# A change to a kernel

A Trainium2 kernel in Tile. Each change is traced through the code before it is run; then its result is given, and at the end why.

## The inputs

From the reference program:

~~~python
D_MODEL = 2048
BATCH = 1
SEQ = 256
DEPTH = 1
D_MIX = D_MODEL
REC_HEADS = 8
REC_DK = 128
REC_DV = 128
REC_WIDTH = REC_HEADS * REC_DV
REC_CHUNK = 64
ATT_HEADS = 8
ATT_DH = 128
ATT_KV_HEADS = 2
ATT_GROUP = ATT_HEADS // ATT_KV_HEADS
ATT_WIDTH = ATT_HEADS * ATT_DH
IDX_HEADS = 8
IDX_DIM = 64
TOPK_MAX = 256
Q_BLOCK = 128
N_GROUPS = 4
EXPERTS_PER_GROUP = 8
N_EXPERTS = N_GROUPS * EXPERTS_PER_GROUP
TOPK_IN_GROUP = 2
D_EXPERT = 512
EPS = 1e-6
IN_WIDTHS = (REC_HEADS * REC_DK,
             REC_HEADS * REC_DK,
             REC_WIDTH,
             REC_WIDTH,
             ATT_WIDTH,
             ATT_KV_HEADS * ATT_DH,
             ATT_KV_HEADS * ATT_DH,
             IDX_HEADS * IDX_DIM,
             IDX_DIM,
             IDX_HEADS)
IN_COLS = sum(IN_WIDTHS)
kernel_name = 'hymba_hgrn2_dsa_hmoe_adaln'
_drawn_inputs = setup_inputs
def setup_inputs(seed: int = 0) -> dict:
    key = jax.random.key(seed)
    ks = jax.random.split(key, 20)
    f32 = jnp.float32
    nrm = lambda k, shape, s: jax.random.normal(k, shape, f32) * s
    return {
        'x': nrm(ks[0], (BATCH, SEQ, D_MODEL), 1.0),
        'c': nrm(ks[1], (BATCH, D_MODEL), 1.0),
        'w_ada': nrm(ks[2], (DEPTH, D_MODEL, 6 * D_MODEL), 0.5 * D_MODEL ** -0.5),
        'b_ada': nrm(ks[3], (DEPTH, 6 * D_MODEL), 0.02),
        'g_norm_mix': 1.0 + nrm(ks[4], (DEPTH, D_MODEL), 0.02),
        'w_in': nrm(ks[5], (DEPTH, D_MODEL, IN_COLS), D_MODEL ** -0.5),
        'lb_logits': nrm(ks[6], (DEPTH + 1, REC_HEADS * REC_DK), 0.5),
        'g_rec_out': 1.0 + nrm(ks[7], (DEPTH, REC_WIDTH), 0.02),
        'g_att_out': 1.0 + nrm(ks[8], (DEPTH, ATT_WIDTH), 0.02),
        'w_out': nrm(ks[9], (DEPTH, D_MIX, D_MODEL), D_MIX ** -0.5),
        'g_norm_ffn': 1.0 + nrm(ks[10], (DEPTH, D_MODEL), 0.02),
        'w_router_group': nrm(ks[11], (DEPTH, D_MODEL, N_GROUPS), D_MODEL ** -0.5),
        'b_router_group': nrm(ks[12], (DEPTH, N_GROUPS), 0.01),
        'w_router_expert': nrm(ks[13], (DEPTH, D_MODEL, N_EXPERTS), D_MODEL ** -0.5),
        'b_router_expert': nrm(ks[14], (DEPTH, N_EXPERTS), 0.01),
        'w_expert_gate': nrm(ks[15], (DEPTH, N_EXPERTS, D_MODEL, D_EXPERT), D_MODEL ** -0.5),
        'w_expert_up': nrm(ks[16], (DEPTH, N_EXPERTS, D_MODEL, D_EXPERT), D_MODEL ** -0.5),
        'w_expert_down': nrm(ks[17], (DEPTH, N_EXPERTS, D_EXPERT, D_MODEL), D_EXPERT ** -0.5),
        'g_final': 1.0 + nrm(ks[18], (D_MODEL,), 0.02),
    }
def setup_inputs(seed=0):
    import zlib
    import numpy as np
    out = dict(_drawn_inputs(seed))
    spreads = {}
    factors = {'g_norm_mix': 2.772,
     'lb_logits': 5.966,
     'g_rec_out': 7.045,
     'g_att_out': 8.0,
     'g_norm_ffn': 4.498,
     'b_router_group': 8.0,
     'b_router_expert': 6.576,
     'g_final': 2.847}
    for name, (base, spread) in spreads.items():
        noise = np.random.default_rng([zlib.crc32(name.encode()), seed]).standard_normal(out[name].shape)
        drawn = base * np.exp(spread * noise) if base else spread * noise
        out[name] = __import__('jax').numpy.asarray(drawn.astype(out[name].dtype))
    for name, factor in factors.items():
        out[name] = (out[name] * factor).astype(out[name].dtype)
    return out
~~~

## The kernel

This version passes the check below. Parts that the changes do not touch are left out, as marked.

~~~python
from contextlib import ExitStack
import concourse.bass as bass
import concourse.tile as tile
from concourse import mybir
from concourse.bass import ds
from concourse._compat import with_exitstack
F32 = mybir.dt.float32
F32R = mybir.dt.float32r
I32 = mybir.dt.int32
AF = mybir.ActivationFunctionType
ALU = mybir.AluOpType
AX = mybir.AxisListType
PSUM = bass.MemoryType.PSUM
P = 128
D = 2048
S = 256
KD = D // P
IN_COLS = 6216
NE = 32
FE = 512
SLOTS = 64
CAP = SLOTS
# ... lines 23 to 30 stand in the diff
ENG_A = ("EE", "DE", "DE", "DE")
# ... lines 32 to 44 stand in the diff
def bcast(ap, shape):
    return ap.to_broadcast(list(shape))
@with_exitstack
def layer_kernel(ctx: ExitStack, tc: tile.TileContext, x, c, w_ada, b_ada, g_norm_mix, w_in, lb_logits,
# ... lines 49 to 64 left out
    cst = ctx.enter_context(tc.tile_pool(name="cst", bufs=1))
    jp = cst.tile([P, P], F32, name="jp")
    POOL.iota(jp, pattern=[[1, P]], base=0, channel_multiplier=-1, allow_small_or_imprecise_dtypes=True)
    pidx = cst.tile([P, 1], F32, name="pidx")
    POOL.iota(pidx, pattern=[[0, 1]], base=0, channel_multiplier=1, allow_small_or_imprecise_dtypes=True)
    ident = cst.tile([P, P], F32, name="ident")
    DVE.tensor_scalar(ident, jp, 0.0, None, op0=ALU.is_equal)
    later = jp
    DVE.tensor_scalar(later, jp, 0.0, None, op0=ALU.is_gt)
    first4 = cst.tile([P, P], F32, name="first4")
# ... lines 75 to 81 stand in the diff
    for q in range(4):
        DVE.memset(sel4[32 * q:32 * q + 1, q:q + 1], 1.0)
    ones = cst.tile([P, P], F32, name="ones")
    DVE.memset(ones, 1.0)
    iota_s = cst.tile([P, SLOTS], F32, name="iota_s")
    POOL.memset(iota_s, -2.0)
    POOL.iota(iota_s[:, :CAP], pattern=[[1, CAP]], base=0, channel_multiplier=0, allow_small_or_imprecise_dtypes=True)
    w4 = cst.tile([P, 4], F32, name="w4")
    POOL.iota(w4, pattern=[[-1, 4]], base=4, channel_multiplier=0, allow_small_or_imprecise_dtypes=True)
    w32 = cst.tile([P, NE], F32, name="w32")
    POOL.iota(w32, pattern=[[-1, NE]], base=NE, channel_multiplier=0, allow_small_or_imprecise_dtypes=True)
    mhalf = cst.tile([P, 8], F32, name="mhalf")
# ... lines 94 to 98 left out
    ring = ctx.enter_context(tc.tile_pool(name="ring", bufs=1))
    mixa = ctx.enter_context(tc.tile_pool(name="mixa", bufs=1))
    free = [(ring, f"w{i}") for i in range(NR)]
    loads = []
    ready = {}
    def load(key, src):
        loads.append((key, src))
    def pump(most=99):
        while loads and free and most:
            most -= 1
            key, src = loads.pop(0)
            pool, tag = free.pop(0)
            t = pool.tile([P, D], F32, name=tag, tag=tag)
# ... lines 112 to 118 left out
            ready[key] = v, (pool, tag)
    def take(key):
        if key not in ready:
            pump()
        return ready[key][0]
    def drop(key):
        free.append(ready.pop(key)[1])
        pump()
    def ada_load(key, vec, k0, nk, c0, ncol):
        load(key, ada_pk[:, k0:k0 + nk, vec * D + c0:vec * D + c0 + ncol])
    SH1, SC1, GT1, SH2, SC2, GT2 = range(6)
# ... lines 130 to 132 left out
    def unit(key, src, **kw):
        load(key, src)
        for half in range(2):
            units.append(dict(key=key, half=half, **kw))
    def event(*ev):
        events.setdefault(max(len(units) - 1 - NSP + EV_LAG, 0), []).append(ev)
# ... lines 139 to 141 left out
    def w_unit(g, kq, first, last):
        unit(("w", g, kq), in_kp[:, 4 * kq:4 * kq + 4, g * 512:g * 512 + 512], kind="w", g=g, kq=kq, first=first,
             last=last)
    pairs = [(b_, q) for b_ in range(1, 4) for q in range(4)]
    def pair_load():
        b_, q = pairs.pop(0)
# ... lines 148 to 150 left out
    for i, (g, kq) in enumerate([(g, 0) for g in order] + [(g, 1) for g in order[:AHEAD]]):
        w_unit(g, kq, True, True)
        if i in PAIRS:
            pair_load()
    rows = [(v, k) for vs in ROW_ORDER for k in range(KD) for v in vs]
    def row_load():
        v, k = rows.pop(0)
        if k == 0 and v in (GT1, GT2):
            load(("bias", v), b_ada[:, v * D:v * D + D])
        ada_load((v, k), v, k, 1, 0, D)
        return v, k
    def row_event():
        event("u", *row_load())
    n_b = 0
    for i, g in enumerate(order):
        if not i:
            unit(("ikw",), in_kp[:, :, 6144:6216], kind="k")
        kqs = (2, 3) if i < AHEAD else (1, 2, 3)
        for kq in kqs:
            w_unit(g, kq, kq == kqs[0], kq == 3)
            for _ in range(ROWS_B[n_b]):
                row_event()
            n_b += 1
    for part in (1, 0):
        for n in range(4):
            if not part and n % 2 == 0:
                load(("x", n // 2), x_rows[:, :, 512 * n:512 * n + 1024])
            for kq in (2 * part, 2 * part + 1):
                unit(("o", n, kq), out_kp[:, 4 * kq:4 * kq + 4, 512 * n:512 * n + 512], kind="o", n=n, kq=kq,
# ... lines 180 to 186 stand in the diff
    for e0 in range(0, NE, 2):
        if e0 == NE - 2:
            load(("gf",), g_final.rearrange("(o d) -> o d", o=1))
        for e in (e0, e0 + 1):
            for kq in range(4):
                load(("gate", e, kq), gate_pk[e, :, kq])
                load(("up", e, kq), up_pk[e, :, kq])
        if e0 < NE - 2:
            for f in range(4):
                for e in (e0, e0 + 1):
                    load(("down", e, f), down_kp[e, :, f:f + 1, :])
            continue
        for n in range(4):
            for f in range(2 if n == 3 else 1):
                for e in (e0, e0 + 1):
                    d = down_kp[e, :, :, 512 * n:512 * n + 512]
                    load(("down", e, n, f), d[:, 2 * f:2 * f + 2] if n == 3 else d)
    pre_x, mix_x, low_x, top_x, hgr_x, ps_x = (ExitStack() for _ in range(6))
    big = pre_x.enter_context(tc.tile_pool(name="big", bufs=1))
    psA = ps_x.enter_context(tc.tile_pool(name="psA", bufs=1, space=PSUM))
    mix = mix_x.enter_context(tc.tile_pool(name="mix", bufs=1))
    hgr = hgr_x.enter_context(tc.tile_pool(name="hgr", bufs=1))
    acc2 = hgr.tile([P, D], F32, name="acc2")
    hl1 = low_x.enter_context(tc.tile_pool(name="hl1", bufs=1))
    hl0 = top_x.enter_context(tc.tile_pool(name="hl0", bufs=1))
    X = [[pool.tile([P, 4, S], F32R, name=f"{nm}{j}") for nm in ("hi", "lo")]
         for j, pool in enumerate((hl0, hl1, big, big))]
# ... lines 214 to 219 left out
    for g in (0, 1):
        t2 = mixa.tile([P, D], F32, name=f"TT{g}", tag=f"TT{g}")
        t2s.append(t2)
        T += [t2[:, 0:1024], t2[:, 1024:2048]]
# ... lines 224 to 229 stand in the diff
    pump(2)
    SP.dma_start(small[0:16], g_norm_mix[0].rearrange("(k p) -> k p", p=P))
    SP.dma_start(small[16:32], lb_logits.rearrange("l (k p) -> (l k) p", p=P))
    SP.dma_start(small[32:40], g_rec_out[0].rearrange("(k p) -> k p", p=P))
    SP.dma_start(small[40:48], g_att_out[0].rearrange("(k p) -> k p", p=P))
    SP.dma_start(small[48:80], b_ada[0, 0:2 * D].rearrange("(k p) -> k p", p=P))
# ... lines 236 to 239 left out
    bc2 = big.tile([P, 3, KD], F32, name="bc2")
    def pj():
        return psA.tile([P, 512], F32, name="pj", tag="pj", bufs=4)
    m_tags = [f"m{i}" for i in range(4)]
    def mx(name="mx"):
        m_tags.append(m_tags.pop(0))
        return psA.tile([P, 512], F32, name=name, tag=m_tags[-1], bufs=1)
    def hold(name):
        return psA.tile([P, 512], F32, name=name, tag=m_tags[0], bufs=1), m_tags.pop(0)
    cact = cst.tile([P, KD], F32, name="cact")
    ACT.activation(cact, cin, AF.Silu)
    crep = cst.tile([P, KD, 32], F32, name="crep")
    DVE.tensor_copy(crep, bcast(cact[:, :, None], [P, KD, 32]))
    cols = big.tile([P, 80], F32, name="cols")
    g1c, grec, gatt = cols[:, 0:16], cols[:, 32:40], cols[:, 40:48]
    bsh1, bsc1 = cols[:, 48:64], cols[:, 64:80]
    lbc = big.tile([P, 3, 8], F32, name="lbc")
    def vectors():
        t = mx()
# ... lines 259 to 268 left out
    ssq = big.tile([P, 2, 2], F32, name="ssq")
    rst = big.tile([P, 2], F32, name="rst")
    def normed():
# ... lines 272 to 275 left out
        rsqrt(rst, rst, 1.0 / D)
# ... lines 277 to 279 left out
        for k2 in range(8):
            t = mx()
            tv = t.rearrange("p (a b) -> p a b", b=S)
# ... lines 283 to 287 left out
            if k2 % 2:
                ACT.activation(lo2, tv, AF.Copy)
            else:
                DVE.tensor_copy(lo2, tv)
    A1 = big.tile([P, 2, KD], F32, name="A1")
    def halves(src, h_, l_):
        ACT.activation(h_, src, AF.Copy)
        DVE.tensor_tensor(l_, src, h_, op=ALU.subtract)
    def accumulate(ac, wt, k, on_dve):
        ck = cact[:, k:k + 1]
        if on_dve:
            DVE.scalar_tensor_tensor(ac, wt, ck, ac, op0=ALU.mult, op1=ALU.add)
        else:
            ACT.activation(wt, wt, AF.Copy, scale=ck)
            POOL.tensor_tensor(ac, ac, wt, op=ALU.add)
    def product(out_, quad, k, wt, first, last):
        PE.matmul(out_[32 * quad:32 * quad + 32], crep[:, k, :], wt, start=first, stop=last, skip_group_check=True,
                  tile_position=(0, 32 * quad))
    held, accs = {}, {}
    def gem(b_, q):
        for v in (SC1, SH1):
            eng = ENG_A[b_][v == SH1]
            if not q:
                if eng == "E":
                    held[v] = hold("ev")
                else:
                    j = 1024 * (b_ % 2) + 512 * (v == SH1)
                    accs[v] = acc2[:, j:j + 512]
                    DVE.memset(accs[v], 0.0)
            wt = take((v, b_, q))
            for r in range(4):
                k = 4 * q + r
                if eng == "E":
                    product(held[v][0], k % 4, k, wt[:, r, :], k < 4, k >= 12)
                else:
                    accumulate(accs[v], wt[:, r, :], k, eng == "D")
            drop((v, b_, q))
            if q == 3 and eng == "E":
# ... lines 326 to 332 stand in the diff
            vec_, rhs = accs[(SC1, SH1)[v]], first4[:, 0:1] if ENG_A[b_][v] == "E" else ones[:, 0:1]
            for j in range(4):
                PE.matmul(t[:, 4 * v + j:4 * v + j + 1], vec_[:, j * P:j * P + P], rhs, start=True, stop=True)
        s4 = slice(4 * b_, 4 * b_ + 4)
# ... lines 337 to 341 left out
        for k2 in range(2):
# ... lines 343 to 347 left out
            s2 = slice(2 * k2, 2 * k2 + 2)
            halves(x2, X[b_][0][:, s2], X[b_][1][:, s2])
    xor_i = big.tile([P, 32], I32, name="xor_i")
    col_i = big.tile([P, 32], I32, name="col_i")
    lmask = big.tile([P, 5, 32], I32, name="lmask")
    dmask = big.tile([P, 32], F32, name="dmask")
    gt_f = big.tile([P, 32], F32, name="gt_f")
    lo_f = big.tile([P, 32], F32, name="lo_f")
    cm = big.tile([P, P], F32, name="cm")
# ... lines 357 to 368 left out
    P_ = {}
    def open_att():
        top_x.close()
        att = top_x.enter_context(tc.tile_pool(name="att", bufs=1))
        P_.update(hgr=hgr, att=att, sc=[att.tile([P, P * (m + 1)], F32, name=f"sc{m}") for m in range(2)],
                  ik=att.tile([P, S], F32, name="ik"), iwc=att.tile([P, 2, 8], F32, name="iwc"),
                 iwr=att.tile([P, S], F32, name="iwr"))
# ... lines 376 to 381 left out
    def cut(src, i):
        n = src.shape[1] * src.shape[2]
        wh, wl = (big.tile([P, 1024], F32R, name=nm, tag=nm, bufs=NSP)[:, :n].rearrange("p (a b) -> p a b", b=src.shape[2])
                  for nm in ("wh", "wl"))
        ACT.activation(wh, src, AF.Copy)
# ... lines 387 to 390 left out
    def three_fm(bk, k, wh, wl, js, start, stop):
        for j in js:
            o, c_ = bk[j // 2][:, S * (j % 2):S * (j % 2) + S], slice(j * P, j * P + P)
            PE.matmul(o, wh[:, c_], hi(k), start=bool(start and j % 2 == 0), stop=False, skip_group_check=True)
            PE.matmul(o, wh[:, c_], lo(k), start=False, stop=False, skip_group_check=True)
            PE.matmul(o, wl[:, c_], hi(k), start=False, stop=bool(stop), skip_group_check=True)
    def three(ps, k, m, wh, wl, start, stop):
        ms = slice(m * P, m * P + P)
        PE.matmul(ps, hi(k)[:, ms], wh, start=bool(start), stop=False, skip_group_check=True)
        PE.matmul(ps, hi(k)[:, ms], wl, start=False, stop=False, skip_group_check=True)
        PE.matmul(ps, lo(k)[:, ms], wh, start=False, stop=bool(stop), skip_group_check=True)
    def index_keys(t):
        ACT.activation(P_["iwr"][64:72], t[64:72, :S], AF.Copy, scale=8 ** -0.5)
        DVE.tensor_copy(P_["ik"][0:64], t[0:64, :S])
    def index_shift():
        ik, iwr, iwc = (P_[n] for n in ("ik", "iwr", "iwc"))
        t = mx()
        PE.matmul(t[64:128, :S], ident[0:64, 0:64], ik[0:64, :], start=True, stop=True)
        for m in range(2):
            PE.transpose(t[:, 256 + 8 * m:264 + 8 * m], iwr[64:72, m * P:m * P + P], ident[64:72, 64:72])
        DVE.tensor_copy(ik[64:128], t[64:128, :S])
        DVE.tensor_copy(iwc, t[:, 256:272].rearrange("p (m h) -> p m h", h=8))
    def indexer(m):
        att, sc, ik, iwc = (P_[n] for n in ("att", "sc", "ik", "iwc"))
        nk = P * (m + 1)
        for c4 in range(2):
            ts = [mx(), mx()]
            for c2 in range(2):
                for j in range(2):
                    pj_ = slice(64 * j, 64 * j + 64)
                    PE.matmul(ts[j][:, S * c2:S * c2 + nk], iq[pj_, 2 * c4 + c2, m * P:m * P + P], ik[pj_, :nk],
                              start=True, stop=True, tile_position=(64 * j, 0))
            for j in range(2):
                rel = att.tile([P, 2, S], F32, name="rel", tag="ex", bufs=2)
                tv = ts[j].rearrange("p (a b) -> p a b", b=S)[:, :, :nk]
# ... lines 426 to 434 left out
        dg = slice(m * P, m * P + P)
# ... lines 436 to 444 left out
    def attention():
# ... lines 446 to 448 left out
        def logits(u):
# ... lines 450 to 455 left out
            t = mx()
            for j in range(2):
                h = 2 * p + j
                PE.matmul(t[:, S * j:S * j + nk], aq(h)[:, m * P:m * P + P], akT[:, h // 4, :nk],
                          start=True, stop=True)
            tv = t.rearrange("p (a b) -> p a b", b=S)[:, :, :nk]
            e = ex[u] = att.tile([P, 2, S], F32, name="ex", tag="ex", bufs=2)
# ... lines 463 to 470 left out
        def turn(u):
            m, p = u
            t = mx()
# ... lines 474 to 478 left out
            if m:
                ACT.activation(q, tv, AF.Copy)
            else:
                ACT.activation(q[:, :, 0, :], tv[:, :, 0, :], AF.Copy)
        def pv(u):
            m, p = u
            t = mx()
# ... lines 486 to 492 left out
        def tail(m):
# ... lines 494 to 504 left out
            for g in range(2):
                t = mx()
# ... lines 507 to 514 left out
        for i in range(n + 4):
            if 0 <= i - 4 < n:
                pv(units[i - 4])
                if (i - 4) % 4 == 3:
                    tails.append(tail((i - 4) // 4))
# ... lines 520 to 524 left out
            if tails and next(tails[0], 0) == 0:
                tails.pop(0)
# ... lines 527 to 529 left out
    AX2 = [f_[:, :, P:S] for f_ in fea[0:2]]
    def hgrn(hf):
# ... lines 532 to 540 left out
        ks = hgr.tile([P, 4, S], F32, name="ks", tag="ks", bufs=1)
        qp = hgr.tile([P, 4, S], F32, name="qp", tag="qp", bufs=1)
        tot = hgr.tile([P, 1024], F32, name="tot", tag="tot", bufs=1)
        comb = hgr.tile([P, 8, 32], F32, name="comb", tag="comb", bufs=1)
        ACT.activation(ks, f, AF.Copy, bias=1.0, scale=-1.0)
        DVE.tensor_tensor(qp, q, f, op=ALU.mult)
        yield
        def blocks(qq):
            t = mx()
# ... lines 550 to 561 left out
        for i in range(8):
# ... lines 563 to 565 left out
            elif h == 32:
                for w in range(4):
                    pw = slice(32 * w, 32 * w + 32)
                    ACT.activation(AT[hf][pw, :, pw], comb[pw], AF.Copy, scale=P ** -0.5)
                t = mx()
# ... lines 571 to 577 left out
                for w in (0, 2):
                    ACT.activation(AT[hf][32 * w:32 * w + 32, :, 32 * w + 32:32 * w + 64],
                                   tv[32 * w:32 * w + 32], AF.Copy, scale=P ** -0.5)
            elif h == 64:
                t = mx()
# ... lines 583 to 588 left out
                ACT.activation(AT[hf][0:64, :, 64:128], tv[0:64], AF.Copy, scale=P ** -0.5)
            else:
                t = mx()
                tv = t.rearrange("p (a b) -> p a b", b=P)
                for j in range(4):
                    PE.matmul(tv[:, j, :], ks[:, j, 0:P], qp[:, j, P:S], start=True, stop=True)
                ACT.activation(AX2[hf], tv, AF.Copy, scale=P ** -0.5)
# ... lines 596 to 619 left out
    def hgrn_out(hf, m):
        hgr = P_["hgr"]
        ri, rg = tok[4 + hf], tok[6 + hf]
        t = mx()
# ... lines 624 to 639 left out
        t = mx()
# ... lines 641 to 648 left out
    def job(name, gen, *needs):
        jobs.append((name, gen, needs))
# ... lines 651 to 661 left out
    A2 = cst.tile([P, 2, KD], F32, name="A2c")
    vec = {}
    def columns(v, gs):
        t = mx()
        for r in range(4):
            PE.matmul(t[:, 4 * r:4 * r + 4], gs.rearrange("s (p r) -> s r p", r=4)[:, r, :], sel4, start=True,
                      stop=True)
        j = int(v == SH2)
        DVE.tensor_tensor(A2[:, j].rearrange("p (n r) -> p n r", r=4), t[:, :KD].rearrange("p (r n) -> p n r", r=4),
                          bc2[:, j].rearrange("p (n r) -> p n r", r=4), op=ALU.add)
        if v == SC2:
            DVE.scalar_tensor_tensor(A2[:, 0], A2[:, 0], 1.0, bc2[:, 2], op0=ALU.add, op1=ALU.mult)
        wa = wrA if v == SC2 else wr
        DVE.tensor_tensor(wa, wr, bcast(A2[:, j, :, None], [P, KD, 36]), op=ALU.mult)
        if v == SH2:
# ... lines 677 to 684 stand in the diff
    def vector_end(v):
# ... lines 686 to 693 stand in the diff
        bank_, tag = held.pop(v)
# ... lines 695 to 707 stand in the diff
        DVE.tensor_copy(cb, t[:, 0:36])
    wrA = cst.tile([P, KD, 36], F32, name="wrA")
    cb = cst.tile([P, 36], F32, name="cb")
    adds = []
    def add(n):
        for v, k, h, ac, first in adds[:n]:
            sl = slice(1024 * h, 1024 * h + 1024)
            wt, ah = take((v, k))[:, 0, sl], ac[:, sl]
            if first:
                DVE.tensor_scalar(ah, wt, cact[:, k:k + 1], None, op0=ALU.mult)
            else:
                DVE.scalar_tensor_tensor(ah, wt, cact[:, k:k + 1], ah, op0=ALU.mult, op1=ALU.add)
            if h:
# ... lines 721 to 743 stand in the diff
            if v in (GT1, GT2):
                br = take(("bias", v))
                for q in range(4):
                    PE.matmul(held[v][0][32 * q:32 * q + 32], ones[0:1, 0:32], br[0:1, 512 * q:512 * q + 512],
                              start=True, stop=False, skip_group_check=True, tile_position=(0, 32 * q))
                drop(("bias", v))
        wt = take((v, k))
        for q in range(4):
            product(held[v][0], q, k, wt[:, 0, 512 * q:512 * q + 512],
                    k == 0 and v not in (GT1, GT2), k == KD - 1 and v not in part_acc)
        drop((v, k))
    def happen(ev):
        if ev[0] == "a":
            gem(*ev[1:])
            if ev[2] == 3:
# ... lines 759 to 765 stand in the diff
            u = units[i]
            w = take(u["key"])
            n = w.shape[1] // 2
            pieces[i] = cut(w[:, n * u["half"]:n * u["half"] + n], i)
            if u["half"]:
                drop(u["key"])
    deferred = {}
    ev_at = [0]
    def soon(i, f, *args):
        deferred.setdefault(i, []).append((f, args))
    done_g = set()
    def after_group(g):
# ... lines 778 to 781 left out
        elif g == 9:
            job("att", attention(), ("idx", 0), ("idx", 1))
        elif g in (0, 1):
            job(("rec", g), hgrn(g), *[("rec", 0)] * g)
        elif g in (6, 7, 4, 5) and {g, (g + 2 if g < 6 else g - 2)} <= done_g:
            hf = g % 2
            job(("gate", hf), hgrn_gate(hf))
            for m in range(2):
                job(("out", hf, m), hgrn_out(hf, m), ("gate", hf), ("rec", hf))
# ... lines 791 to 798 left out
    def open_mixed():
# ... lines 800 to 802 left out
        X[0:2] = [[hlx.tile([P, 4, S], F32R, name=f"{nm}{j}") for nm in ("hx", "lx")] for j in range(2)]
        for g in range(2):
            mixed_halves(1, g)
    def open_router():
        top_x.close()
        hgr_x.close()
        mix_x.close()
        gtp = pre_x.enter_context(tc.tile_pool(name="gtp", bufs=1))
        ex1 = ctx.enter_context(tc.tile_pool(name="ex1", bufs=1, side="right"))
# ... lines 812 to 821 stand in the diff
        for m in range(2):
            if part:
                ACT.activation(tok[8 + n][:, m, :], banks["o"][m], AF.Copy)
                continue
            tmp = right["ex1"].tile([P, 512], F32, name="tmp", tag="tmp", bufs=TB)
            DVE.tensor_tensor(tmp, banks["o"][m], tok[8 + n][:, m, :], op=ALU.add)
            DVE.tensor_tensor(tmp, tmp, vec[GT1][:, sl], op=ALU.mult)
            xs = right["xp"][:, m, 4 * n:4 * n + 4, :]
            DVE.tensor_tensor(xs.rearrange("t r p -> t p r"), xin[:, m].rearrange("t (p r) -> t p r", r=4),
                              tmp.rearrange("t (p r) -> t p r", r=4), op=ALU.add)
            ACT.activation(tmp, xs.rearrange("t r p -> t (r p)"), AF.Square, accum_out=right["ss4"][:, m, n:n + 1])
        if not part and n % 2:
# ... lines 834 to 840 stand in the diff
            for a in range(2):
                for m in range(2):
                    PE.transpose(tv[:, a, m * P:m * P + P], xp[:, m, 4 * n + 2 * b + a, :], ident)
            if b:
                DVE.tensor_copy(ht[:, 2:4, :], tv)
            else:
                ACT.activation(ht[:, 0:2, :], tv, AF.Copy)
        return ht
    def router_logits(n, ht):
        if not n:
            banks["r"] = hold("lg")[0]
        for r in range(4):
            k = 4 * n + r
# ... lines 854 to 864 stand in the diff
    def finish(i):
        ev_at[0] = i
        for ev in events.get(i, []):
            happen(ev)
    right = {}
# ... lines 870 to 883 left out
    for j, ap in enumerate((b_ada[0, SC2 * D:SC2 * D + D], b_ada[0, SH2 * D:SH2 * D + D], g_norm_ffn[0])):
        SP.dma_start(bc2[:, j].rearrange("p (n r) -> p n r", r=4), fcol(ap))
    wrv = wr.rearrange("p (n r) e -> p n r e", r=4)
# ... lines 887 to 891 left out
    for i, u in enumerate(units):
        if i == 8:
            masks()
        if x_at[0] is None and ("att" in ended and i >= first_o - 4 or i == first_o):
# ... lines 896 to 901 left out
        if u["kind"] == "k":
# ... lines 903 to 905 left out
            wh, wl = pieces.pop(i)
            t = banks["k"][:72, :S]
            for r in range(8):
# ... lines 909 to 911 left out
                PE.matmul(t, wh[:, r, :], lo(k), start=False, stop=k == KD - 1)
            split(i + NSP)
            if half:
                open_att()
                index_keys(banks["k"])
                soon(i + 1, index_shift)
# ... lines 918 to 920 left out
        if u["kind"] == "w":
            first, last = u["first"] and not u["half"], u["last"] and u["half"]
            bk, k0 = "w", 4 * u["kq"] + 2 * u["half"]
        else:
            first, last = u["kq"] % 2 == 0 and not u["half"], u["kq"] % 2 and u["half"]
# ... lines 926 to 933 left out
        wh, wl = pieces.pop(i)
        fm = u.get("g") in FM
        for r in range(2):
            k, st_, sp_ = k0 + r, first and r == 0, last and r == 1
            if fm:
                three_fm(banks[bk], k, wh[:, r], wl[:, r], range(4), st_, sp_)
            elif u.get("g") == 10:
                three_fm(banks[bk], k, wh[:, r], wl[:, r], range(2), st_, sp_)
                for m in range(2):
                    three(banks[bk][1][:, S * m:S * m + S], k, m, wh[:, r, S:2 * S], wl[:, r, S:2 * S],
# ... lines 944 to 947 left out
        if last and bk == "w":
            g = u["g"]
            for b in range(2):
# ... lines 951 to 953 left out
                else:
                    ACT.activation(Tb, banks["w"][b], AF.Copy)
        split(i + NSP)
        if last and bk == "w" and u["kq"] == 3:
            soon(i + LAG, after_group, u["g"])
        due(i)
        if last and bk == "o":
            out_evac(u["part"], u["n"])
            if not u["part"]:
                soon(i + 2, lambda n=u["n"]: soon(ev_at[0] + 2, router_logits, n, router_part(n)))
# ... lines 964 to 968 left out
            finish(i)
    pre_x.close()
    ringb = ctx.enter_context(tc.tile_pool(name="ringb", bufs=1))
# ... lines 972 to 987 stand in the diff
    def affine(o, i, k, on_act):
        if on_act:
            ACT.activation(o, i, AF.Identity, bias=A2[:, 1, k:k + 1], scale=A2[:, 0, k:k + 1])
        else:
            DVE.tensor_scalar(o, i, A2[:, 0, k:k + 1], A2[:, 1, k:k + 1], op0=ALU.mult, op1=ALU.add)
    el = ex1.tile([P, 2, 36], F32, name="el")
# ... lines 994 to 996 left out
    def rt(*shape):
        n_r[0] += 1
        return ex1.tile([P, 2, *shape], F32, name=f"r{n_r[0]}")
# ... lines 1000 to 1014 left out
    em = rt(NE)
# ... lines 1016 to 1020 left out
    v1, s1 = first_max(em, NE, w32)
    DVE.scalar_tensor_tensor(em, s1, -2e38, em, op0=ALU.mult, op1=ALU.add)
    v2, s2 = first_max(em, NE, w32)
# ... lines 1024 to 1030 left out
    sel, comb, slot = rt(NE), rt(NE), rt(NE)
    DVE.tensor_tensor(sel, s1, s2, op=ALU.add)
    DVE.tensor_tensor(s1, s1, bcast(c1[:, :, None], [P, 2, NE]), op=ALU.mult)
    DVE.tensor_tensor(s2, s2, bcast(c2[:, :, None], [P, 2, NE]), op=ALU.mult)
    DVE.tensor_tensor(comb, s1, s2, op=ALU.add)
    t = mx()
    PE.matmul(t[:, 0:NE], later, sel[:, 0, :], start=True, stop=True)
    PE.matmul(t[:, NE:2 * NE], ones, sel[:, 0, :], start=True, stop=False)
    PE.matmul(t[:, NE:2 * NE], later, sel[:, 1, :], start=False, stop=True)
# ... lines 1040 to 1047 stand in the diff
        return psB.tile([P, 512], F32, name=tag, tag=tag, bufs=bufs)
    def one_hots(e0):
        G = ex2.tile([P, 2, P], F32, name="G", tag="G", bufs=2)
        Sg = ex2.tile([P, 2, P], F32, name="Sg", tag="Sg", bufs=2)
        for m in range(2):
            for j in range(2):
                DVE.tensor_scalar(G[:, m, 64 * j:64 * j + 64], iota_s, slot[:, m, e0 + j:e0 + j + 1],
                                  rs2[:, m:m + 1], op0=ALU.is_equal, op1=ALU.mult)
        for m in range(2):
# ... lines 1057 to 1064 stand in the diff
            tv = t.rearrange("p (k s) -> p k s", k=4)
            for r in range(4):
                for m in range(2):
                    PE.matmul(tv[:, r, :], xp[:, m, 4 * kq + r, :], G[:, m, :], start=m == 0, stop=m == 1)
            for r in range(4):
                affine(XT[:, 4 * kq + r, :], tv[:, r, :], 4 * kq + r, kq % 2)
    def back(made, e0):
        Sg = made[1]
        ST = ex2.tile([P, S], F32R, name="ST", tag="ST", bufs=2)
        ws = ex2.tile([P, 1], F32, name="ws", tag="ws", bufs=2)
        t = bank("st", 2)
        for m in range(2):
            PE.transpose(t[:, m * P:m * P + P], Sg[:, m, :], ident)
        for m in range(2):
            PE.matmul(t[:, S:S + 2], Sg[:, m, :], comb[:, m, e0:e0 + 2], start=m == 0, stop=m == 1)
        DVE.tensor_copy(ST, t[:, :S])
        for j in range(2):
            DVE.tensor_copy(ws[64 * j:64 * j + 64], t[64 * j:64 * j + 64, S + j:S + j + 1])
        return ST, ws
    def gate_up(e, j, XT, after):
        t = bank("gu", 2)
        for kq in range(4):
            wg, wu = take(("gate", e, kq)), take(("up", e, kq))
            for r in range(4):
                k = 4 * kq + r
                xk = XT[:, k, 64 * j:64 * j + 64]
                PE.matmul(t[0:64], xk, wg[:, r, :], start=k == 0, stop=k == KD - 1, skip_group_check=True,
                          tile_position=(0, 0))
                PE.matmul(t[64:128], xk, wu[:, r, :], start=k == 0, stop=k == KD - 1, skip_group_check=True,
                          tile_position=(0, 64))
# ... lines 1095 to 1101 stand in the diff
    def hidden(gu):
        t = bank("st", 2)
# ... lines 1104 to 1110 stand in the diff
        return he
    def down_one(t, he, f, wd, n):
        for j in range(2):
            PE.matmul(t[64 * j:64 * j + 64], he[j][:, f, :], wd[j], start=f == 0, stop=f == 3, skip_group_check=True,
                      tile_position=(0, 64 * j))
    def scaled(t, n, ws):
        ye = ex1.tile([P, 512], F32, name="ye", tag="tmp", bufs=TB)
        yh, yl = (ex2.tile([P, 512], F32R, name=nm, tag="yhl", bufs=4) for nm in ("yh", "yl"))
        DVE.scalar_tensor_tensor(ye, t, ws, gt2b[:, 512 * n:512 * n + 512], op0=ALU.mult, op1=ALU.mult)
        halves(ye, yh, yl)
        return yh, yl
    def down(e0, he):
        ts = [bank("dn", 4) for _ in range(4)]
        for f in range(4):
            wd = [take(("down", e0 + j, f)) for j in range(2)]
            for n in range(4):
                down_one(ts[n], he, f, [w[:, 0, 512 * n:512 * n + 512] for w in wd], n)
            for j in range(2):
                drop(("down", e0 + j, f))
        return ts
    def down_last(n, he, ws):
        t = bank("dn", 4)
        for h in range(2 if n == 3 else 1):
            wd = [take(("down", NE - 2 + j, n, h)) for j in range(2)]
            for f in (range(2 * h, 2 * h + 2) if n == 3 else range(4)):
                down_one(t, he, f, [w[:, f - 2 * h, :] for w in wd], n)
            for j in range(2):
                drop(("down", NE - 2 + j, n, h))
        return scaled(t, n, ws)
    def scatter(n, ye, ST, ms=range(2), tags=("st", "st")):
        sl = slice(512 * n, 512 * n + 512)
        for m in ms:
            t = bank(tags[m], 2)
            for i in range(2):
                PE.matmul(t, ST[:, m * P:m * P + P], ye[i], start=i == 0, stop=i == 1)
            DVE.tensor_tensor(xr[:, m, sl], t, xr[:, m, sl], op=ALU.add)
    ssf = ex2.tile([P, 2, 4], F32, name="ssf")
    rsf = ex2.tile([P, 2], F32, name="rsf")
    def squares(n):
# ... lines 1150 to 1155 stand in the diff
    wov, ovn, flag = rt(NE), ex1.tile([P, 1], F32, name="ovn"), ex1.tile([1, 1], I32, name="flag")
    def overflow():
        DVE.tensor_scalar(wov, slot, CAP - 0.5, None, op0=ALU.is_ge)
        DVE.tensor_reduce(ovn, wov, axis=AX.XY, op=ALU.add)
        DVE.tensor_tensor(wov, wov, comb, op=ALU.mult)
        t = bank("st", 2)
# ... lines 1162 to 1167 stand in the diff
            t = bank("st", 2)
            PE.matmul(t, first4[0:1], gfb[0:1, 512 * n:512 * n + 512], start=True, stop=True)
            ACT.activation(gfb[:, 512 * n:512 * n + 512], t, AF.Copy)
        return gfb
    def by_gain(n):
        for m in range(2):
            DVE.tensor_tensor(xg[m][:, 512 * n:512 * n + 512], xr[:, m, 512 * n:512 * n + 512],
# ... lines 1175 to 1178 left out
    def piece(n, m):
        if prev:
            scatter(n, prev[2][n], prev[1][0], (m,))
    for e0 in range(0, NE, 2):
        XT, back_ = cur
        he, last = [], []
        def after0(kq):
            if not e0:
                if kq == 0:
                    gate(GT2, gs2, lambda: bank("st", 2))
                elif kq == 1:
# ... lines 1190 to 1195 stand in the diff
            if kq == 0:
                piece(1, 1)
                he.append(hidden(gu))
                scale_next(2)
            elif kq == 1:
                piece(2, 0)
                scale_next(3)
            elif kq == 2:
# ... lines 1204 to 1209 left out
        if e0 + 2 < NE:
            made = one_hots(e0 + 2)
        gu = gate_up(e0, 0, XT, after0)
        gu = gate_up(e0 + 1, 1, XT, after1)
        if e0 + 2 < NE:
            gather(made, (0, 1))
            he.append(hidden(gu))
            gather(made, (2, 3))
            cur = made[2], back(made, e0 + 2)
            prev = down(e0, he), back_, {}
            continue
        gfb = last[0]
        he.append(hidden(gu))
        xg = []
        for j in range(2):
            pool, tag = free.pop(0)
            xg.append(pool.tile([P, D], F32, name=tag, tag=tag))
        before = None
        for n in range(5):
            ye = down_last(n, he, back_[1]) if n < 4 else None
            if before is not None:
                scatter(n - 1, before, back_[0], tags=("st", "gu"))
# ... lines 1232 to 1234 left out
            before = ye
        by_gain(2)
    over = nc.values_load(flag, min_val=0, max_val=2 * S)
    with tc.If(over > 0):
        ecnt = ex2.tile([P, 1], F32, name="ecnt")
# ... lines 1240 to 1246 stand in the diff
                t = bank("st", 2)
                tv = t.rearrange("p (k s) -> p k s", k=4)
                for r in range(4):
                    PE.matmul(tv[:, r, :], xp[:, m, 4 * kq + r, :], dg, start=True, stop=True)
                for r in range(4):
                    affine(xt[:, 4 * kq + r, :], tv[:, r, :], 4 * kq + r, False)
            hT2.append(xt)
        with tc.For_i(0, NE) as e:
            wc = ex2.tile([P, 2], F32, name="wc", tag="wc", bufs=1)
            oh = ex2.tile([P, NE], F32, name="oh", tag="oh", bufs=1)
# ... lines 1257 to 1262 left out
            for kq in range(4):
                for src, bk, (pool, tag) in ((gate_pk, gb_, free[0]), (up_pk, ub_, free[1])):
                    wt = pool.tile([P, D], F32, name=tag, tag=tag).rearrange("p (a b) -> p a b", b=FE)
                    SP.dma_start(wt, src[ds(e, 1), :, kq].rearrange("o p k f -> p (o k) f"))
                    for m in range(2):
                        for r in range(4):
                            k = 4 * kq + r
# ... lines 1270 to 1276 stand in the diff
                for f in range(4):
                    PE.transpose(t[:, f * P:f * P + P], sg[:, f * P:f * P + P], ident)
                he = right["ex1"].tile([P, 512], F32, name="ye", tag="tmp", bufs=TB)
                DVE.tensor_copy(he, t)
                heT.append(he)
            for n in range(4):
                sl = slice(512 * n, 512 * n + 512)
                pool, tag = free[n % 2]
                wt = pool.tile([P, D], F32, name=tag, tag=tag).rearrange("p (a b) -> p a b", b=512)
                SP.dma_start(wt, down_kp[ds(e, 1), :, :, sl].rearrange("o p f d -> p (o f) d"))
                for m in range(2):
# ... lines 1288 to 1294 stand in the diff
            squares(n)
        for n in range(3):
            by_gain(n)
    DVE.tensor_reduce(rsf, ssf, axis=AX.X, op=ALU.add)
    rsqrt(rsf, rsf, 1.0 / D)
    for m in range(2):
        r, sl = rsf[:, m:m + 1], slice(1536, 2048)
        ACT.activation(xg[m][:, 0:1024], xg[m][:, 0:1024], AF.Copy, scale=r)
        DVE.scalar_tensor_tensor(xg[m][:, sl], xr[:, m, sl], r, gfb[:, sl], op0=ALU.mult, op1=ALU.mult)
# ... lines 1304 to 1309 left out
_OUTS = [((1, S, D), 'float32')]
def kernel(**inputs):
# ... lines 1312 to 1316 left out
    for name in _INS:
        a = _np.ascontiguousarray(inputs[name])
        arrays[f"in_{name}_dram"] = a
        args.append(nc.dram_tensor(f"in_{name}_dram", a.shape, mybir.dt.from_np(a.dtype), kind="ExternalInput").ap())
    for i, (shape, dtype) in enumerate(_OUTS):
        dt = mybir.dt.from_np(_np.dtype(dtype))
        args.append(nc.dram_tensor(f"out_{i}_dram", shape, dt, kind="ExternalOutput").ap())
# ... lines 1324 to 1327 left out
~~~

## The check

Each version is built for the chip and then run in the instruction-level simulator with its race detector on. The run must end, and the outputs must be finite and agree with the reference within bounds. A version can fail by a data race, a semaphore race, a deadlock, NaN or inf, wrong values, a read of memory that it has not written, or a refusal by the build. The simulator fills memory that was never written with NaN and refuses most reads of bytes that still belong to an earlier tile. Tile gives a tile its slot at its first write; tiles of one tag take their slots in the order in which the code first writes them, while other ready work may be reordered; a deadlock over slots is found when the kernel is built.

## Change 1, to the kernel above

~~~diff
--- before.py
+++ after.py
@@ -23,8 +23,7 @@
 EPS = 1e-6
 FM = (11, 8, 9, 2, 0, 3, 1)
 NADV = (1, 1, 2)
-NR, NRC, NRB = 7, 1, 3
-ROWS_Z = (2, 1, 4)
+NR, NRC, NRB = 7, 3, 3
 NSP = 3
 LAG = 1
 TB = 2
@@ -32,13 +31,13 @@
 ROW_ORDER = ((4,), (3,), (2,), (5,))
 K_D, END_LAG = 13, 2
 ORDER = [11, 10, 8, 9, 2, 0, 3, 1, 4, 6, 5, 7]
-D_B, D_J, D_C, D_Z, J_MAX = (1,), (1, 1, 0), (1, 0), (1, 0), 0
+D_B, D_J, D_C, J_MAX = (1,), (0,), (0,), 0
 EV_LAG, EV_FIRST = 0, True
 SUBS_A, SUBS_B, SUBS_C = (0,), (0,), (0,)
-PAIRS = (0, 2, 4, 6, 8, 10, 12, 13, 14, 15, 16, 17)
-AHEAD = 6
-ROWS_B = (1, 1, 2) * 10
-ROWS_C = (1, 1, 1, 1, 1, 1, 1, 1, 1, 1, 1, 1, 1, 1, 1, 1)
+PAIRS = (0, 2, 3, 5, 7, 8, 10, 12, 13, 15, 17, 18)
+AHEAD = 8
+ROWS_B = (3, 2, 3, 2, 2, 2, 2) * 4
+ROWS_C = (0,) * 16
 NEG = -1e30
 MASKED = -1.6e38
 TAKEN = -3.2e38
@@ -75,7 +74,6 @@
     DVE.memset(first4, 0.0)
     for q in range(4):
         DVE.memset(first4[32 * q:32 * q + 1], 1.0)
-    wr = cst.tile([P, KD, 36], F32, name="wr")
     brow = cst.tile([1, 36], F32, name="brow")
     sel4 = cst.tile([P, 4], F32, name="sel4")
     DVE.memset(sel4, 0.0)
@@ -180,7 +178,7 @@
                      part=part)
                 for _ in range(ROWS_C[8 * (1 - part) + 2 * n + kq % 2]):
                     row_event()
-    last_rows = [row_load() for _ in range(len(rows))]
+    assert not rows
     gate_pk = w_gate.rearrange("e (n p r) f -> e p n r f", p=P, r=4)
     up_pk = w_up.rearrange("e (n p r) f -> e p n r f", p=P, r=4)
     down_kp = w_down.rearrange("e (f p) d -> e p f d", p=P)
@@ -224,6 +222,7 @@
     tok = [t_.rearrange("p (m e) -> p m e", m=2) for t_ in T]
     fea = [t_.rearrange("p (j s) -> p j s", j=4) for t_ in T]
     xT = [fea[7], fea[5], hgr.tile([P, 4, S], F32, name="ks", tag="ks"), hgr.tile([P, 4, S], F32, name="qp", tag="qp")]
+    wr = big.tile([P, KD, 36], F32, name="wr")
     small = big.tile([80, P], F32, name="small")
     cin = big.tile([P, KD], F32, name="cin")
     SP.dma_start(cin, c[0].rearrange("(p k) -> p k", p=P))
@@ -326,7 +325,7 @@
                 bank_, tag = held.pop(v)
                 accs[v] = hgr.tile([P, 4, P], F32, name="ho", tag="ho", bufs=2).rearrange("p a b -> p (a b)")
                 ACT.activation(accs[v], bank_, AF.Copy)
-                m_tags.insert(0, tag)
+                m_tags.append(tag)
     def fold1(b_, meanwhile=None):
         t = mx()
         for v in range(2):
@@ -677,8 +676,8 @@
             DVE.tensor_reduce(cb, wa.rearrange("p k e -> p e k"), axis=AX.X, op=ALU.add)
             DVE.tensor_tensor(cb[0:1], cb[0:1], brow, op=ALU.add)
             soon(ev_at[0] + 2, sum_cb)
-    def gate(v, gs, bank_of=mx):
-        for n in range(4):
+    def gate(v, gs, bank_of=mx, ns=range(4)):
+        for n in ns:
             t, sl = bank_of(), slice(512 * n, 512 * n + 512)
             PE.matmul(t, first4[32 * n:32 * n + 1], gs[32 * n:32 * n + 1], start=True, stop=True)
             ACT.activation(vec[v][:, sl], t, AF.Copy)
@@ -686,8 +685,7 @@
         if v in part_acc:
             add(len(adds))
             ac = part_acc.pop(v)
-            if ac is acc2:
-                owner[0] = None
+            owner[0] = None
             for q in range(4):
                 PE.matmul(held[v][0][32 * q:32 * q + 32], ones[:, 0:32], ac[:, 512 * q:512 * q + 512], start=False,
                           stop=True, skip_group_check=True, tile_position=(0, 32 * q))
@@ -695,13 +693,22 @@
         nm = "gs1" if v == GT1 else "gs"
         gs = (right["ex1"] if v == GT2 else big).tile([P, 512], F32, name="gs", tag=nm, bufs=1)
         ACT.activation(gs, bank_, AF.Copy)
-        m_tags.insert(0, tag)
+        m_tags.append(tag)
         return gs
     def use(v, gs):
-        if v == GT1 and GT1 not in vec:
-            soon(ev_at[0] + 2, use, v, gs)
-            return
-        (gate if v in (GT1, GT2) else columns)(v, gs)
+        if v != GT1:
+            columns(v, gs)
+        elif v not in vec:
+            ended_vec[v] = gs
+        else:
+            for n in range(4):
+                soon(ev_at[0] + 1 + n, gate, v, gs, mx, (n,))
+    ended_vec = {}
+    def last_vector():
+        if "ex1" in right:
+            ended_vec[GT2] = vector_end(GT2)
+        else:
+            soon(ev_at[0] + 2, last_vector)
     def sum_cb():
         t = mx()
         PE.matmul(t[:, 0:36], ones, cb, start=True, stop=True)
@@ -721,23 +728,22 @@
                 drop((v, k))
         adds[:n] = []
     part_acc, owner, n_row = {}, [None], [0]
-    def on_dve(v, k, late):
-        if late or v not in held:
+    def on_dve(v, k):
+        if v not in held:
             return False
         n_row[0] += 1
         if v == GT2:
-            return GT2 in vec and bool(D_Z[n_row[0] % len(D_Z)])
+            return False
         pat = D_C if ev_at[0] >= first_o - NSP else D_J if len([j for j in jobs if set(j[2]) <= ended]) > J_MAX else D_B
         return owner[0] in (None, v) and GT1 not in vec and k < K_D and bool(pat[n_row[0] % len(pat)])
-    def row(v, k, late=False):
-        if on_dve(v, k, late):
-            ac = vec[GT2] if v == GT2 else acc2
+    def row(v, k):
+        if on_dve(v, k):
+            ac = acc2
             for h in range(2):
                 adds.append((v, k, h, ac, v not in part_acc))
             add(2)
             part_acc[v] = ac
-            if v != GT2:
-                owner[0] = v
+            owner[0] = v
             return
         if v not in held:
             held[v] = hold("ev")
@@ -759,7 +765,9 @@
                 soon(ev_at[0] + 1, fold1, ev[1])
         else:
             row(*ev[1:])
-            if ev[2] == KD - 1 and ev[1] != GT2:
+            if ev[2] == KD - 1 and ev[1] == GT2:
+                soon(ev_at[0] + END_LAG, last_vector)
+            elif ev[2] == KD - 1:
                 soon(ev_at[0] + END_LAG, lambda v=ev[1]: soon(ev_at[0] + 2, use, v, vector_end(v)))
     def split(i):
         if i < len(units):
@@ -812,10 +820,11 @@
         ringc = ctx.enter_context(tc.tile_pool(name="ringc", bufs=1, side="right"))
         vec[GT1] = gtp.tile([P, D], F32, name="gt1b")
         vec[GT2] = ex1.tile([P, D], F32, name="gt2b")
-        right.update(ex1=ex1, xp=ex1.tile([P, 2, KD, P], F32, name="xp"), xr=ex1.tile([P, 2, D], F32, name="xr"),
-                     ss4=ex1.tile([P, 2, 4], F32, name="ss4"))
+        right.update(ex1=ex1, xp=ex1.tile([P, 2, KD, P], F32, name="xp"), ss4=ex1.tile([P, 2, 4], F32, name="ss4"))
         free.extend((ringc, f"x{j}") for j in range(NRC))
         pump()
+        if GT1 in ended_vec:
+            use(GT1, ended_vec.pop(GT1))
     def out_evac(part, n):
         sl = slice(512 * n, 512 * n + 512)
         xin = None if part else take(("x", n // 2))[:, :, 512 * (n % 2):512 * (n % 2) + 512]
@@ -834,7 +843,7 @@
             free.append((mixa, f"TT{n // 2}"))
             drop(("x", n // 2))
     def router_part(n):
-        xp, ht = right["xp"], right["ex1"].tile([P, 4, S], F32, name="h2t", tag="h2t", bufs=2)
+        xp, ht = right["xp"], right["ex1"].tile([P, 4, S], F32, name="h2t", tag="h2t", bufs=1)
         for b in range(2):
             t = mx()
             tv = t.rearrange("p (a s) -> p a s", a=2)
@@ -854,11 +863,6 @@
             for m in range(2):
                 PE.matmul(banks["r"][:, 64 * m:64 * m + 36], ht[:, r, m * P:m * P + P], wrA[:, k, :],
                           start=k == 0 and m == 0, stop=k == KD - 1, skip_group_check=True)
-        xp = right["xp"]
-        for m in range(2):
-            sl = slice(512 * n, 512 * n + 512)
-            ACT.activation(right["xr"][:, m, sl].rearrange("t (p r) -> t p r", r=4),
-                           xp[:, m, 4 * n:4 * n + 4, :].rearrange("t r p -> t p r"), AF.Copy)
     def due(i):
         for f, args in deferred.pop(i, []):
             f(*args)
@@ -972,16 +976,9 @@
     ex2 = ctx.enter_context(tc.tile_pool(name="ex2", bufs=1))
     free.extend((ringb, f"v{i}") for i in range(NRB))
     pump()
-    def more_rows(n):
-        for key in last_rows[:n]:
-            row(*key, late=True)
-        last_rows[:n] = []
-    more_rows(ROWS_Z[0])
     ht = router_part(3)
-    more_rows(ROWS_Z[1])
     router_logits(3, ht)
-    more_rows(ROWS_Z[2])
-    ex1, xp, xr, gt2b = right["ex1"], right["xp"], right["xr"], vec[GT2]
+    ex1, xp, xr, gt2b = right["ex1"], right["xp"], ex2.tile([P, 2, D], F32, name="xr"), vec[GT2]
     rs2 = ex1.tile([P, 2], F32, name="rs2")
     DVE.tensor_reduce(rs2, right["ss4"], axis=AX.X, op=ALU.add)
     rsqrt(rs2, rs2, 1.0 / D)
@@ -1040,8 +1037,7 @@
     DVE.scalar_tensor_tensor(slot, t[:, 0:2 * NE].rearrange("p (m e) -> p m e", m=2), 1.0, sel,
                              op0=ALU.add, op1=ALU.mult)
     DVE.tensor_scalar(slot, slot, -1.0, None, op0=ALU.add)
-    more_rows(len(last_rows))
-    gs2 = vector_end(GT2)
+    gs2 = ended_vec[GT2]
     ps_x.close()
     psB = ctx.enter_context(tc.tile_pool(name="psB", bufs=1, space=PSUM))
     def bank(tag, bufs):
@@ -1057,8 +1053,10 @@
             for j in range(2):
                 DVE.tensor_scalar(Sg[:, m, 64 * j:64 * j + 64], iota_s, slot[:, m, e0 + j:e0 + j + 1], None,
                                   op0=ALU.is_equal)
-        return G, Sg, ex2.tile([P, KD, P], F32, name="XT", tag="XT", bufs=2)
+        return [G, Sg]
     def gather(made, kqs):
+        if len(made) < 3:
+            made.append(ex2.tile([P, KD, P], F32, name="XT", tag="XT", bufs=1))
         G, _, XT = made
         for kq in kqs:
             t = bank("dn", 4)
@@ -1095,7 +1093,7 @@
             drop(("gate", e, kq))
             drop(("up", e, kq))
             if kq == 3:
-                gu = ex1.tile([P, 512], F32, name="gu", tag="h2t", bufs=2)
+                gu = gub[:, j]
                 ACT.activation(gu, t, AF.Copy)
             after(kq)
         return gu
@@ -1104,7 +1102,7 @@
         tv = t.rearrange("p (f s) -> p f s", f=4)
         for f in range(4):
             PE.transpose(tv[:, f, :], gu[:, f * P:f * P + P], ident)
-        sg = ex2.tile([P, 4, 64], F32, name="sg", tag="sg", bufs=2)
+        sg = ex2.tile([P, 4, 64], F32, name="sg", tag="sg", bufs=1)
         he = ex2.tile([P, 4, 64], F32, name="he", tag="he", bufs=4)
         ACT.activation(sg, tv[:, :, 0:64], AF.Silu)
         DVE.tensor_tensor(he, tv[:, :, 64:128], sg, op=ALU.mult)
@@ -1150,6 +1148,7 @@
         for m in range(2):
             jk = right["ex1"].tile([P, 512], F32, name="jkf", tag="tmp", bufs=TB)
             ACT.activation(jk, xr[:, m, 512 * n:512 * n + 512], AF.Square, accum_out=ssf[:, m, n:n + 1])
+    gub = ex1.tile([P, 2, 512], F32, name="gub", tag="h2t", bufs=1)
     made = one_hots(0)
     gather(made, range(4))
     cur = made[2], back(made, 0)
@@ -1162,6 +1161,10 @@
         PE.matmul(t[0:1, 0:1], ovn, ones[:, 0:1], start=True, stop=True)
         DVE.tensor_copy(flag, t[0:1, 0:1])
     prev = None
+    def natural(n):
+        for m in range(2):
+            ACT.activation(xr[:, m, 512 * n:512 * n + 512].rearrange("t (p r) -> t p r", r=4),
+                           xp[:, m, 4 * n:4 * n + 4, :].rearrange("t r p -> t p r"), AF.Copy)
     def spread_final():
         gfb = take(("gf",))
         for n in range(4):
@@ -1190,6 +1193,7 @@
                     overflow()
             if e0 == NE - 2 and kq == 0:
                 last.append(spread_final())
+                natural(kq)
             if kq:
                 piece((kq - 1) // 2, (kq - 1) % 2)
         def after1(kq):
@@ -1240,7 +1244,11 @@
         DVE.memset(ecnt, float(NE))
         hT2 = []
         for m in range(2):
-            xt = ex2.tile([P, KD, P], F32, name="XT", tag="XT", bufs=2)
+            if m:
+                pool, tag = free[2]
+                xt = pool.tile([P, D], F32, name=tag, tag=tag).rearrange("p (k s) -> p k s", s=P)
+            else:
+                xt = ex2.tile([P, KD, P], F32, name="XT", tag="XT", bufs=1)
             dg = ex2.tile([P, P], F32, name="dg", tag="G", bufs=2)
             DVE.tensor_scalar(dg, ident, rs2[:, m:m + 1], None, op0=ALU.mult)
             for kq in range(4):
@@ -1270,7 +1278,7 @@
                             PE.matmul(bk[m], hT2[m][:, k, :], wt[:, r, :], start=k == 0, stop=k == KD - 1)
             heT = []
             for m in range(2):
-                sg = ex1.tile([P, 512], F32, name="gu", tag="h2t", bufs=2)
+                sg = gub[:, m]
                 ACT.activation(sg, gb_[m], AF.Silu)
                 DVE.tensor_tensor(sg, ub_[m], sg, op=ALU.mult)
                 t = bank("gu", 2)
@@ -1288,7 +1296,7 @@
                     t = bank("st", 2)
                     for f in range(4):
                         PE.matmul(t, heT[m][:, f * P:f * P + P], wt[:, f, :], start=f == 0, stop=f == 3)
-                    ye = ex1.tile([P, 512], F32, name="gu", tag="h2t", bufs=2)
+                    ye = gub[:, m]
                     DVE.scalar_tensor_tensor(ye, t, wc[:, m:m + 1], gt2b[:, sl], op0=ALU.mult, op1=ALU.mult)
                     DVE.tensor_tensor(xr[:, m, sl], xr[:, m, sl], ye, op=ALU.add)
         for n in range(4):
~~~

### Trace

1. Hunks in diff order.
 - Constants: NRC 1→3, `ROWS_Z` and `D_Z` gone, new `PAIRS`, `AHEAD = 8`, `ROWS_B`, `ROWS_C` all zero, D_J and D_C zero.
 - `wr` moves from `cst` to `big`.
 - `assert not rows` replaces `last_rows`.
 - `gem` and `vector_end`: the PSUM tag returns by `append`, not `insert(0)`.
 - `gate` gains `ns`; `use` is reworked, `ended_vec` and `last_vector` are new.
 - `on_dve` and `row` lose `late` and the GT2 accumulation into `vec[GT2]`.
 - `happen`: the end of GT2 schedules `last_vector`.
 - `open_router`: `xr` leaves `ex1`; a pending GT1 is used there.
 - `h2t` goes to bufs 1; `router_logits` loses its copy into `xr`.
 - The tail loses `more_rows`; `xr` becomes an `ex2` tile; `gs2 = ended_vec[GT2]`.
 - `one_hots`/`gather`: XT is made lazily, bufs 1. `gub` replaces the `gu` tiles; `sg` bufs 1.
 - `natural(n)` is defined, and called in `after0`.
 - Overflow branch: the second XT sits in a ring slot, and `gub` is used.

2. Row schedule. Does `assert not rows` hold? `rows` has 4 vectors × 16 = 64 entries. The second loop has 12 groups: the first 8 with kqs (2, 3), the other 4 with (1, 2, 3), so 16 + 12 = 28 visits. `ROWS_B` is (3,2,3,2,2,2,2)*4: each seven sum to 16, four times is 64, and it has 28 entries. The list is emptied on the last visit. `PAIRS` has 12 entries, the largest 18, and the first loop runs i from 0 to 12 + 8 − 1 = 19, so all 12 pairs load.

3. `wr` in `big`. Is it read after `pre_x.close()`? The printed reader is `columns` (`DVE.tensor_tensor(wa, wr, ...)`), within the unit loop, and `wrv` is only loaded before it; `router_logits` reads `wrA`, which stays in `cst`. For SH2 `wa` is `wr` itself, and its reduction goes to `cb`, also in `cst`. The deferred columns belong to SC2 and SH2, the first 32 rows, well before the loop ends.

4. GT2. With `v == GT2` `on_dve` returns False, so every GT2 row goes through `product` into the held bank. Its flags: the bias matmul has `start=True`, the products `start=False`, the last `stop` because GT2 is not in `part_acc`. `last_vector` re-arms until "ex1" is in `right`, then stores `ended_vec[GT2]`. The last row event is placed at most at the last w unit minus 3, and 32 o units follow ((2 parts) × 4 × 2 × 2 halves), so `last_vector` has time to run once `open_router` has. The lines that call `open_router` are partly left out; `out_evac` of part 0 needs `right["ex1"]` anyway, so it opens before the loop ends. `gs2` then has a value.

5. GT1. `use` stores in `ended_vec` if `vec` lacks GT1, and `open_router` issues it when `vec[GT1]` exists. The four gates come at ev_at+1 to +4. Whether they precede the first part 0 evacuation depends on the unit at which `open_router` runs, which is in left-out lines; not decided here.

6. Tags moved to the back: `hold` pops the front and `mx` rotates. Appending the released tag only changes when the bank is next used; its evacuation `ACT.activation(..., bank_, AF.Copy)` is traced before any new writer, so Tile orders the reuse.

7. XT, bufs 1. For e0 = 0: one XT, read by gate_up(0) and gate_up(1). Then `gather(made, (0, 1))` for e0 + 2 makes the new XT, first written by `affine` after all gate_up matmuls of the pair are traced. The old tile's last readers are behind no later work that needs the new one, so there is no cycle. `gather` unpacks `G, _, XT = made` after the append, giving three entries; `back` reads `made[1]`.

8. `gub`: [P, 2, 512] F32 is 4 KiB per partition, as is `h2t` [P, 4, 256]. With one slot its first write (`ACT.activation(gu, t, AF.Copy)`) waits for the reads of the last `h2t`, which are in `router_logits(3)`, traced earlier. `hidden(gu)` for half j is traced before the next write of that half.

9. `xr`. Who writes it before its first read? Formerly `router_logits` copied `xp` into `right["xr"]` for n = 0..3. That copy is removed. The new tile is `ex2.tile([P, 2, D], F32, name="xr")`, and the only plain writer is `natural(n)`, which copies columns 512n to 512n+511 for both m.

10. Where is `natural` called? The sole call is in `after0`:
 `if e0 == NE - 2 and kq == 0:` / `last.append(spread_final())` / `natural(kq)`.
 The call has the indentation of `last.append`, so it belongs to that `if`. It runs once, at e0 = 30 with kq = 0, hence only n = 0. Left-out lines are unchanged, and the name `natural` is new, so no hidden call exists.

11. Running the pair loop. At e0 = 0 `prev` is None, so `piece` does nothing. At its end `prev = down(e0, he), back_, {}`. At e0 = 2, after0(kq=1) calls `piece(0, 0)`, which runs `scatter(0, ..., (0,))`: `DVE.tensor_tensor(xr[:, m, sl], t, xr[:, m, sl], op=ALU.add)`. This reads `xr[:, 0, 0:512]`, and no instruction has written that tile yet. By e0 = 28 no copy from `xp` has occurred. At e0 = 30, `natural(0)` overwrites the sums of columns 0 to 511, and columns 512 to 2047 never receive the residual.

12. What lies in those bytes? `ex2` is opened after `pre_x.close()`, so its space can overlay former `big` tiles or those of another closed pool; otherwise it is memory holding the NaN fill. In either case the read is of bytes not written under this tile. No schedule supplies the missing write: no instruction for it precedes the read in the code.

13. Remaining places. In the overflow branch, `free[2]` is distinct from `free[0]` and `free[1]` used for gate and up, so the second XT does not collide with the weights. The `ex2` total (xr +16 KiB, XT −8 KiB, sg −1 KiB) cannot be formed against the limit from the printed lines.

14. Weighing. The build-time items in steps 2 to 8 give no printed failure. The missing initialisation of `xr` is certain on every schedule and is met at the second expert pair, before any output. The forecast is a read of memory not written, or still holding another tile's data; NaN or wrong values would only follow if that read were let through.

Verdict before the run: it reads memory that it has not written, or goes out of bounds (chance of passing: 3 in 100).

### Result

The version read memory that it had not written, or went out of bounds.

~~~text
RuntimeError: Attempt to read data for sbuf tensor xr_5347 (id: 607) accessed memory that's potentially conflicting with
  - wh_5207 (line 383, id: 591)
  - wh_5235 (line 383, id: 595)
~~~

## Trying a fix

Steps 9 to 12 found this: `xr_5347` (id 607) is read unwritten, over bytes last held by `wh_5207` (591) and `wh_5235` (595), both from line 383. All four `natural` copies must precede the second pair's `scatter`; `after0` of pair 0 supplies kq 0 to 3.

~~~diff
--- before.py
+++ after.py
@@ -1192,7 +1192,8 @@
                 elif kq == 1:
                     overflow()
+            if not e0:
+                natural(kq)
             if e0 == NE - 2 and kq == 0:
                 last.append(spread_final())
-                natural(kq)
             if kq:
                 piece((kq - 1) // 2, (kq - 1) % 2)
~~~

`gate_up` calls `after0` for kq 0 to 3, so pair 0 writes all 2048 columns of `xr` for both m before any `scatter` adds to them, and nothing later overwrites the sums. No space or bank is added. The remaining risk is a fault behind the first one, in the single `XT` slot, in `gub` or in the use of `free[2]` in the overflow branch; the printed order of reads and writes speaks against each. Chance of passing: 90 in 100.

The patched version passed the check.

The run confirms that four `natural` calls in pair 0 remove the refused read; the patched version was not run on a chip. The patch cures the fault and gives up no part of the change. "All four `natural` copies must precede the second pair's `scatter`" asks more than is needed: each copy has to precede only the `scatter` of its own columns. No printed line shows another place to mend.

## Why change 1 failed

The rule comes from the check: bytes of a tile have to be written before they are read, and most reads of bytes that still belong to an earlier tile are refused. Before the change `router_logits` copied `xp` into `right["xr"]` for n = 0 to 3, ahead of the pair loop, so each `scatter` added to written columns.

A chip would be harmed too, though this is not run: the sums would start from stale bytes, columns 512 to 2047 would never get the residual, and `natural(0)` would overwrite the earlier expert sums in columns 0 to 511.

The trace in hindsight. The forecast before the run was right and for the right cause. Steps 9 to 11 decided it, and they hold. Of the two cases in step 12, the overlay of former `big` tiles is the one that the message shows.

Recounted: 28 visits and 64 rows, 32 o units, 4 KiB for `gub`, 16 KiB for `xr`. Steps 4 and 5 leaned on left-out lines for when `open_router` runs; step 13 left the space total open. The patched version keeps all those lines, so ordering and space hold in the simulator's run. Whether that run entered the overflow branch is not shown.

To carry over. When a change moves a buffer's initial copy into a new helper, take the helper's call from its indentation, list the loop trips that reach it, and compare them with the first read of each slice, accumulating or not.
